# A change to a kernel

A Trainium2 kernel in raw Bass. Each change is traced through the code before it is run; then its result is given, and at the end why.

## The inputs

From the reference program:

~~~python
D_MODEL = 1024
BATCH = 1
SEQ = 128
DEPTH = 1
DEC_BATCH = 1
DEC_SEQ = 256
PAST_LEN = 128
GRID_W = 64
N_HEADS = 16
QK_NOPE_DIM = 64
QK_ROPE_DIM = 32
V_DIM = 64
Q_LORA = 384
KV_LORA = 256
ROPE_BASE = 10000.0
Q_BLOCK = 128
ATTN_SCALE = 1.0 / math.sqrt(QK_NOPE_DIM + QK_ROPE_DIM)
CONV_C = D_MODEL
CONV_K = 31
CONV_PAD = CONV_K // 2
N_EXPERTS = 64
TOP_K = 8
N_GROUPS = 8
TOPK_GROUPS = 4
EXPERT_FF = 256
ROUTED_SCALE = 2.5
EPS = 1e-6
N_MOD = 6
IN_COLS = Q_LORA + KV_LORA + QK_ROPE_DIM + 2 * CONV_C + 2 * D_MODEL
SPLITS = [Q_LORA, Q_LORA + KV_LORA, Q_LORA + KV_LORA + QK_ROPE_DIM,
          Q_LORA + KV_LORA + QK_ROPE_DIM + 2 * CONV_C]
kernel_name = "hybrid_mla_conformer_moe_dit_step"
_drawn_inputs = setup_inputs
def setup_inputs(seed: int = 0) -> dict:
    key = jax.random.key(seed)
    ks = iter(jax.random.split(key, 40))
    def nrm(shape, scale=1.0):
        return jax.random.normal(next(ks), shape, jnp.float32) * scale
    def gain(shape):
        return 1.0 + 0.05 * jax.random.normal(next(ks), shape, jnp.float32)
    L, D = DEPTH, D_MODEL
    return {
        'x_prompt': nrm((BATCH, SEQ, D)),
        'x_sample': nrm((DEC_BATCH, DEC_SEQ, D)),
        'cache_ckv': nrm((DEC_BATCH, L, PAST_LEN, KV_LORA)),
        'cache_krope': nrm((DEC_BATCH, L, PAST_LEN, QK_ROPE_DIM)),
        'c': nrm((DEC_BATCH, D)),
        'c_ctx': nrm((D,)),
        'mod_w': nrm((L, D, N_MOD * D), 0.5 * D ** -0.5),
        'mod_b': nrm((L, N_MOD * D), 0.02),
        'norm1_g': gain((L, D)),
        'w_in': nrm((L, D, IN_COLS), D ** -0.5),
        'q_norm_g': gain((L, Q_LORA)),
        'w_uq': nrm((L, Q_LORA, N_HEADS * (QK_NOPE_DIM + QK_ROPE_DIM)), Q_LORA ** -0.5),
        'kv_norm_g': gain((L, KV_LORA)),
        'w_ukv': nrm((L, KV_LORA, N_HEADS * (QK_NOPE_DIM + V_DIM)), KV_LORA ** -0.5),
        'w_o_attn': nrm((L, N_HEADS * V_DIM, D), (N_HEADS * V_DIM) ** -0.5),
        'conv_w': nrm((L, CONV_K, CONV_C), CONV_K ** -0.5),
        'conv_b': nrm((L, CONV_C), 0.02),
        'conv_ln_g': gain((L, CONV_C)),
        'conv_ln_b': nrm((L, CONV_C), 0.02),
        'w_pw2': nrm((L, CONV_C, D), CONV_C ** -0.5),
        'w_out': nrm((L, D, D), D ** -0.5),
        'norm2_g': gain((L, D)),
        'router_w': nrm((L, D, N_EXPERTS), D ** -0.5),
        'router_bias': nrm((L, N_EXPERTS), 0.01),
        'exp_w_gate': nrm((L, N_EXPERTS, D, EXPERT_FF), D ** -0.5),
        'exp_w_up': nrm((L, N_EXPERTS, D, EXPERT_FF), D ** -0.5),
        'exp_w_down': nrm((L, N_EXPERTS, EXPERT_FF, D), EXPERT_FF ** -0.5),
        'sh_w_gate': nrm((L, D, EXPERT_FF), D ** -0.5),
        'sh_w_up': nrm((L, D, EXPERT_FF), D ** -0.5),
        'sh_w_down': nrm((L, EXPERT_FF, D), EXPERT_FF ** -0.5),
        'final_g': gain((D,)),
    }
def setup_inputs(seed=0):
    import zlib
    import numpy as np
    out = dict(_drawn_inputs(seed))
    spreads = {}
    factors = {'cache_ckv': 3.012,
     'cache_krope': 4.772,
     'q_norm_g': 8.0,
     'conv_b': 4.098,
     'conv_ln_g': 2.872,
     'conv_ln_b': 4.268}
    for name, (base, spread) in spreads.items():
        noise = np.random.default_rng([zlib.crc32(name.encode()), seed]).standard_normal(out[name].shape)
        drawn = base * np.exp(spread * noise) if base else spread * noise
        out[name] = __import__('jax').numpy.asarray(drawn.astype(out[name].dtype))
    for name, factor in factors.items():
        out[name] = (out[name] * factor).astype(out[name].dtype)
    return out
~~~

## The kernel

This version passes the check below. Parts that the changes do not touch are left out, as marked.

~~~python
from contextlib import ExitStack
import concourse.bass as bass
from concourse import mybir
F32 = mybir.dt.float32
F32R = mybir.dt.float32r
I32 = mybir.dt.int32
ALU = mybir.AluOpType
ACT = mybir.ActivationFunctionType
AX = mybir.AxisListType.X
P = 128
D = 1024
KD = D // P
NT = 3
# ... lines 14 to 22 left out
CW = 400
# ... lines 24 to 33 left out
def constants():
# ... lines 35 to 42 left out
    parts["pick_rows"] = np.repeat(pick, P, axis=1)
# ... lines 44 to 50 left out
    at, n = {}, 0
    for k, v in parts.items():
        at[k] = (n, n + v.shape[1])
        n += v.shape[1]
    return np.concatenate([np.asarray(v, np.float32) for v in parts.values()], axis=1), at
def front_items():
# ... lines 57 to 64 left out
    it += [("pw2", j) for j in range(4)]
# ... lines 66 to 68 left out
def psum_groups():
# ... lines 70 to 90 left out
        if 2 <= h < H + 2:
            g += [("pT", h - 2, 0), ("pT", h - 2, 1)]
# ... lines 93 to 101 stand in the diff
        g += [("shgu", t)]
    g += [("pos",), ("list", 0), ("list", 1)]
# ... lines 104 to 108 left out
def hybrid_step(nc, x_prompt, x_sample, cache_ckv, cache_krope, c, c_ctx, mod_w, mod_b, norm1_g, w_in,
                q_norm_g, w_uq, kv_norm_g, w_ukv, w_o_attn, conv_w, conv_b, conv_ln_g, conv_ln_b, w_pw2,
                w_out, norm2_g, router_w, router_bias, exp_w_gate, exp_w_up, exp_w_down,
                sh_w_gate, sh_w_up, sh_w_down, final_g, consts, at,
# ... lines 113 to 119 left out
    with ExitStack() as ctx:
        base = 16512
        def sb(name, shape, off_kb, dt=F32):
            return nc.alloc_sbuf_tensor_at(name, shape, dt, offset=base + int(off_kb * 1024))
        def sem(name):
            return ctx.enter_context(nc.semaphore(name))
        def dram(name, shape):
            return nc.dram_tensor(name, shape, F32, kind="Internal").ap()
# ... lines 128 to 131 left out
        A = 80
        CN = consts.shape[1]
        con = sb("con", [P, CN], A)
# ... lines 135 to 142 left out
        mx = sb("mx", [P, 2, 16], A + 7.25)
        rounds_f = sb("rounds_f", [P, 4], A + 7.5)
# ... lines 145 to 151 stand in the diff
        lat = sb("lat", [P, NT + 1, LATW], A + 65)
        sgc = sb("sgc", [P, 2, T], A + 75.5)
# ... lines 154 to 158 left out
        xn = sb("xn", [P, NT, D], A + 97)
        junk = sb("junk", [P, D], A + 117)
        vrow = sb("vrow", [P, P], A + 121)
        cwrow = sb("cwrow", [CK, D], A + 121.5)
# ... lines 163 to 185 left out
        g1 = sb("g1", [P, 2, D], A + 89)
        x1 = sb("x1", [P, NT, D], A + 97)
        xt = sb("xt", [P, 2, 512], A + 109)
# ... lines 189 to 195 stand in the diff
        h2l = sb("h2l", [P, KD, T], A + 109, F32R)
        R = A + 9
# ... lines 198 to 216 left out
        shy = sb("shy", [P, NT, D], A + 97)
# ... lines 218 to 220 left out
        xg = [sb(f"xg{i}", [P, D], A + 89 + 4 * i) for i in range(2)]
        xgh = [sb(f"xgh{i}", [P, KD, P], A + 109 + 8 * i, F32R) for i in range(2)]
        xgl = [sb(f"xgl{i}", [P, KD, P], A + 113 + 8 * i, F32R) for i in range(2)]
        ys = [sb(f"ys{i}", [P, D], A + 97 + 4 * i) for i in range(2)]
# ... lines 225 to 232 left out
        tx = [sb(f"tx{i}", [P, D], A + 81 + 4 * i) for i in range(2)]
        tg = sb("tg", [P, 2, D], A + 89)
        tsum = [sb(f"tsum{i}", [P, D], A + 97 + 4 * i) for i in range(2)]
        fgr = sb("fgr", [P, D], A + 105)
        tjunk = sb("tjunk", [P, 512], A + 109)
        tout = [sb(f"tout{i}", [P, D], A + 113 + 4 * i) for i in range(2)]
# ... lines 239 to 245 stand in the diff
            a, b = at[name]
            return con[0:rows, a:b]
        ident, before, ones, iota = (cst_of(n) for n in ("ident", "before", "ones", "iota"))
        cosv = cst_of("cos").rearrange("p (t a f) -> p t a f", t=2, a=2)
        sinv = cst_of("sin").rearrange("p (t a f) -> p t a f", t=2, a=2)
        token = cst_of("token")
        V_G1, V_CB, V_LG, V_LB, V_QG, V_C = 0, 8, 16, 24, 32, 35
# ... lines 253 to 259 stand in the diff
        act_seq, dve_seq, pool_seq = sem("act_seq"), sem("dve_seq"), sem("pool_seq")
        seq = {"a": 0, "v": 0, "p": 0}
        vt_done, cst_done = sem("vt_done"), sem("cst_done")
        ssq_done, rms_v, rms_a, rstd_done, xn_done = (sem(n) for n in ("ssq_done", "rms_v", "rms_a", "rstd_done", "xn_done"))
# ... lines 264 to 274 left out
        mod_done = sem("mod_done")
        ahi_done, alo_done = sem("ahi_done"), sem("alo_done")
        siga_in, sigc_in = sem("siga_in"), sem("sigc_in")
# ... lines 278 to 286 stand in the diff
        rsc_done, mask_done, rtab_done = sem("rsc_done"), sem("mask_done"), sem("rtab_done")
        shs_done, shh_done, shTh_done, shTl_done, shy_done = (
# ... lines 289 to 301 left out
        slots_in, tx_in, tail_in = [sem(f"slots_in{i}") for i in range(4)], [sem(f"tx_in{i}") for i in range(2)], sem("tail_in")
# ... lines 303 to 305 left out
        def link(eng, key, ins):
            s = {"a": act_seq, "v": dve_seq, "p": pool_seq}[key]
            seq[key] += 1
            ins.then_inc(s, 1)
            eng.wait_ge(s, seq[key])
        def got(eng, g):
            b, n = use[g]
            eng.wait_ge(filled[b], n + 1)
            return psum[b]
        def read_by(g):
            k = g[0]
            n = g[1] if len(g) > 1 else 0
            return {
                "vt": lambda: (vt_done, 1), "cw": lambda: (vt_done, 2), "mod": lambda: (mod_done, n + 1),
# ... lines 320 to 326 left out
                "uv": lambda: (v_done, 2 * n + g[2] + 1), "s": lambda: (exp_done, NT * n + g[2] + 1),
# ... lines 328 to 335 stand in the diff
                "shT": lambda: (shTl_done, n + 1), "shd": lambda: (shy_done, 2 * n + g[2] + 1),
            }[k]()
        halves = [n for n in items if n[0] in ("mod", "lat", "wout", "shgu") and n[-1] == 0]
        def wait_used(eng, i):
# ... lines 340 to 346 left out
            elif kind in ("gate", "wo", "pw2"):
# ... lines 348 to 381 left out
        def item_shape(n):
            return {"mod": (4, 512), "lat": (4, 336), "conv": (8, 256), "gate": (8, 256), "uq": (3, 512),
                    "uk": (2, 1024), "uv": (2, 1024), "wo": (8, 256), "pw2": (8, 256), "wout": (4, 512),
# ... lines 385 to 387 left out
            return tile[:, 0:k * w].rearrange("p (k n) -> p k n", k=k)
# ... lines 389 to 394 stand in the diff
        @block.sync
        def _(sp):
            sp.dma_start(con[:, :], consts).then_inc(rows_in, 16)
# ... lines 398 to 404 left out
            sp.dma_start(modr1[4:5, :], mod_b[:, 0:2048]).then_inc(biasrow1_in, 16)
            def src_of(n):
                kind = n[0]
                if kind == "mod":
                    _, b, h = n
                    return mod_w[0, 512 * h:512 * h + 512, 512 * b:512 * b + 512]
                if kind == "lat":
                    _, b, h = n
# ... lines 413 to 417 left out
                if kind in ("wo", "pw2"):
                    return {"wo": w_o_attn, "pw2": w_pw2}[kind][0, :, 256 * n[1]:256 * n[1] + 256]
                if kind == "wout":
                    _, b, h = n
                    return w_out[0, 512 * h:512 * h + 512, 512 * b:512 * b + 512]
                return None
            def load(i):
# ... lines 425 to 428 left out
                dst = cut(raw[s], n)
                src = src_of(n)
                if src is not None:
                    sp.dma_start(dst, src.rearrange("(k p) n -> p k n", p=P)).then_inc(raw_in[s], 16)
                elif n[0] == "conv":
                    j = n[1]
                    for half in range(2):
                        a = LATW + 1024 * half + P * j
                        sp.dma_start(dst[:, :, P * half:P * half + P],
                                     w_in[0, :, a:a + P].rearrange("(k p) n -> p k n", p=P)).then_inc(raw_in[s], 16)
                elif n[0] in ("uk", "uv"):
                    o = 0 if n[0] == "uk" else ND
                    w = w_ukv[0].rearrange("(k p) (h n) -> p k h n", p=P, h=H)
                    for k in range(2):
                        sp.dma_start(dst[:, k, :].rearrange("p (h n) -> p h n", h=H),
                                     w[:, k, :, o:o + ND]).then_inc(raw_in[s], 16)
                elif n[0] == "router":
                    sp.dma_start(dst, router_w[0].rearrange("(p k) n -> p k n", k=KD)).then_inc(raw_in[s], 16)
                elif n[0] == "shgu":
                    for w, src2 in enumerate((sh_w_gate, sh_w_up)):
                        v = src2[0].rearrange("(p k) n -> p k n", k=KD)[:, 4 * n[1]:4 * n[1] + 4, :]
                        sp.dma_start(dst[:, :, FF * w:FF * w + FF], v).then_inc(raw_in[s], 16)
                elif n[0] == "shd":
                    sp.dma_start(dst, sh_w_down[0].rearrange("(p k) n -> p k n", k=2)).then_inc(raw_in[s], 16)
# ... lines 453 to 456 left out
            sp.dma_start(gkv[:, :], kv_norm_g.partition_broadcast(P)).then_inc(small_in, 16)
            sp.dma_start(rbias[:, :], router_bias.partition_broadcast(P)).then_inc(small_in, 16)
            sp.dma_start(lat[:, 3, QL:QL + KVL], cache_ckv[0, 0]).then_inc(small_in, 16)
            sp.dma_start(kr[:, 3 * RD:4 * RD], cache_krope[0, 0]).then_inc(small_in, 16)
            for i in range(4, NI):
# ... lines 462 to 468 left out
                if items[i] == ("wout", 0, 1):
                    sp.wait_ge(pv_out, KD)
                    sp.wait_ge(m_done, 2 * KD)
                    sp.wait_ge(ml_done, KD)
                    sp.dma_start(x1[:, 0, :], x_prompt[0]).then_inc(xr_in, 16)
                    sp.dma_start(x1[:, 1:3, :], x_sample[0].rearrange("(t p) d -> p t d", p=P)).then_inc(xr_in, 16)
                    got(sp, ("pw2", 7))
                    sp.dma_start(g2row[:, :], norm2_g.partition_broadcast(P)).then_inc(g2row_in, 16)
# ... lines 477 to 522 left out
            for n in range(2 * NT):
                t, b = n // 2, n % 2
                if n >= 4:
                    sp.wait_ge(tsum_done, n - 3)
                sp.dma_start(slots[n % 4][:, 0:TOPK, :],
# ... lines 528 to 534 stand in the diff
                        sp.wait_ge(t2_done, 2 * (t - 1))
                    sp.dma_start(tx[t % 2][:, :], x1_d[:, t, :]).then_inc(tx_in[t % 2], 16)
            for t in range(NT):
                sp.wait_ge(y_done, t + 1)
                dst = y_prompt[0] if t == 0 else y_sample[0, (t - 1) * P:t * P, :]
                sp.dma_start(dst, tout[t % 2][:, :]).then_inc(y_out[t % 2], 16)
# ... lines 541 to 544 left out
        def _(pool):
# ... lines 546 to 553 left out
                                   hi[(i - NI) % NHL][:, :].bitcast(F32), ALU.subtract).then_inc(lo_done, 1)
            for i in LO_GATES:
# ... lines 556 to 572 stand in the diff
                pool.wait_ge(rtab_done, 1)
                pool.wait_ge(list_done, listed)
# ... lines 575 to 602 left out
        def _(act):
            def split(i):
# ... lines 605 to 611 left out
                act.activation(hi[(i - NI) % NHL][:, 0:k * w], raw[(i - NI) % NRAW][:, 0:k * w], ACT.Copy).then_inc(hi_done, 1)
            p = got(act, ("vt",))
            act.activation(vt[:, 0:51], p[:, 0:51], ACT.Copy).then_inc(vt_done, 1)
            act.wait_ge(vt_done, 1)
            link(act, "a", act.activation(silc[:, :], vt[:, V_C:V_C + 16], ACT.Silu))
            for cc in range(2):
                ins = act.activation(cst[:, :].rearrange("p (k r) -> p k r", r=4)[:, :, 2 * cc],
                                     silc[:, 8 * cc:8 * cc + 8], ACT.Copy)
                ins.then_inc(cst_done, 1)
            p = got(act, ("cw",))
            act.activation(cwt[:, :], p[:, 0:KD * CK], ACT.Copy).then_inc(vt_done, 1)
            split(0)
            split(1)
            def mod_rows(b, dst):
                g = ("mod", b)
                p = got(act, g)
                act.activation(dst, p[0:4, :], ACT.Copy).then_inc(mod_done, 1)
# ... lines 629 to 642 left out
            for c8 in range(KD):
                act.wait_ge(f_done, c8 + 1)
                act.activation(hTh[:, c8, :], ftmp[:, c8 % 2, :], ACT.Copy).then_inc(fhi_done, 1)
            for b in range(2):
                split(item_no[("lat", b, 0)] + 2)
                split(item_no[("lat", b, 1)] + 2)
                for t in range(NT):
                    p = got(act, ("lat", b, t))
                    act.activation(lat[:, t, 336 * b:336 * b + 336], p[:, 0:336], ACT.Copy).then_inc(lat_done, 1)
# ... lines 652 to 659 left out
            for j in range(KD):
# ... lines 661 to 665 left out
                if j == 1:
                    for k in range(3):
                        act.wait_ge(f_done, KD + k + 1)
                        act.activation(qnh[:, k, :], ftmp[:, k % 2, :], ACT.Copy).then_inc(fhi_done, 1)
                    for k in range(2):
                        p = got(act, ("ckT", k))
                        act.activation(ckh[:, k, :], p[:, :], ACT.Copy).then_inc(fhi_done, 1)
# ... lines 673 to 685 left out
            for b in range(3):
                split(item_no[("uq", b)] + 2)
                for t in range(NT):
                    p = got(act, ("uq", b, t))
                    act.activation(qtok[:, t, 512 * b:512 * b + 512], p[:, :], ACT.Copy).then_inc(qtok_done, 1)
# ... lines 691 to 696 left out
            act.activation(kT[ND:HD, 0, :], p[0:RD, :], ACT.Copy).then_inc(krT_done, 1)
            for i in range(8):
                p = got(act, ("uk", i))
                act.activation(kT[0:ND, 2 * i, :], p[0:ND, :], ACT.Copy).then_inc(kT_done, 1)
                act.activation(kT[0:ND, 2 * i + 1, :], p[ND:P, :], ACT.Copy).then_inc(kT_done, 1)
            for h in range(0, H, 2):
                p = got(act, ("qT", h))
                act.activation(qT[:, h, :], p[0:HD, 0:T], ACT.Copy).then_inc(qT_act, 1)
            split(item_no[("uv",)] + 2)
            for kt in range(4):
                for b in range(2):
                    p = got(act, ("uv", kt, b))
                    act.activation(V[:, kt, 512 * b:512 * b + 512], p[:, :], ACT.Copy).then_inc(v_done, 1)
# ... lines 710 to 719 left out
            for h in range(H + 4):
                if h < H:
                    exps(h)
                if h >= 4 and h % 2 == 0:
                    i = (h - 4) // 2
                    p = got(act, ("pv", i))
                    act.activation(aT[:, i, :], p[:, 0:T], ACT.Copy).then_inc(pv_out, 1)
                if h < H:
                    b = 4 + h // 2
                    split(item_no[("mod", b, h % 2)] + 2)
                    if h % 2 == 1:
                        mod_rows(b, modr2[0:4, 512 * (b - 4):512 * (b - 4) + 512])
                if 2 <= h < H + 2:
# ... lines 733 to 735 left out
                    act.activation(pT[:, 0:512], p[:, :], ACT.Copy).then_inc(pTv_done, 1)
                    p = got(act, ("pT", h - 2, 1))
                    act.activation(pT[:, 512:896], p[:, 0:384], ACT.Copy).then_inc(pTa_done, 1)
            act.wait_ge(pv_out, KD)
            for k in range(KD):
                act.activation(aTh[:, k, :], aT[:, k, :], ACT.Copy).then_inc(ahi_done, 1)
# ... lines 742 to 750 left out
            for k in range(KD):
# ... lines 752 to 758 left out
                act.activation(znh[:, k, :], zf[:, k % 2, :], ACT.Copy).then_inc(znh_done, 1)
            for j in (2, 3):
                split(item_no[("wo", j)] + 2)
            for j in range(4):
                split(item_no[("pw2", j)] + 2)
# ... lines 764 to 776 stand in the diff
            for t in range(NT):
                act.wait_ge(x1_done, NT + t + 1)
                if t:
                    act.wait_ge(ssq2_done, t)
# ... lines 781 to 787 stand in the diff
            split(item_no[("router",)] + 2)
            for t in range(NT):
# ... lines 790 to 796 left out
            def gate_up_hi(i, k, q):
# ... lines 798 to 802 left out
                dst = hi[s][:, :].rearrange("p (k w n) -> p k w n", w=2, k=4)
                act.activation(dst, src, ACT.Copy).then_inc(ghi_done, 1)
            def down_hi(i, k):
# ... lines 806 to 809 left out
                act.activation(hi[s][:, :], raw[s][:, :], ACT.Copy).then_inc(dhi_done, 1)
            def turn_hi(i, k):
# ... lines 812 to 815 left out
                for b in range(2):
                    act.activation(xgh[k % 2][:, 4 * b:4 * b + 4, :],
                                   psum[2 + b][:, :].rearrange("p (k n) -> p k n", k=4), ACT.Copy).then_inc(xgh_done, 1)
# ... lines 819 to 824 left out
            def hidden_hi(i, k):
# ... lines 826 to 829 left out
                act.activation(hdh[k % 2][:, :], psum[4][:, 0:FF], ACT.Copy).then_inc(hdh_done, 1)
            def rows_out(i, k):
# ... lines 832 to 835 left out
                act.activation(ys[k % 2][:, 0:512], psum[6][:, :], ACT.Copy)
                act.activation(ys[k % 2][:, 512:D], psum[7][:, :], ACT.Copy).then_inc(ys_done, 1)
# ... lines 838 to 855 left out
            for t in range(NT):
                p = got(act, ("shT", t))
                act.activation(shTh[:, t, :], p[:, 0:FF], ACT.Copy).then_inc(shTh_done, 1)
            act.wait_ge(x1_out, 16)
            act.wait_ge(h2_done, NT)
            for t in range(NT):
                for b in range(2):
# ... lines 863 to 869 stand in the diff
                for b in range(2):
# ... lines 871 to 879 left out
        def _(dve):
# ... lines 881 to 893 left out
            for cc in range(2):
                dve.tensor_tensor(cst[:, :].rearrange("p (k r) -> p k r", r=4)[:, :, 2 * cc + 1],
                                  silc[:, 8 * cc:8 * cc + 8],
                                  cst[:, :].rearrange("p (k r) -> p k r", r=4)[:, :, 2 * cc].bitcast(F32),
# ... lines 898 to 900 left out
            for i in range(8):
                split(i + 2)
                if i == 1:
                    dve.wait_ge(ssq_done, NT)
                    dve.tensor_scalar(stat[:, 4:7], stat[:, 0:3], 1.0 / D, EPS, ALU.mult, ALU.add).then_inc(rms_v, 1)
                if i == 3:
# ... lines 907 to 909 left out
                    for t in range(NT):
                        dve.tensor_scalar(xn[:, t, :], x[:, t, :], stat[:, 12 + t:13 + t], None, ALU.mult).then_inc(xn_done, 1)
# ... lines 912 to 914 left out
            for cc in range(2):
                dve.scalar_tensor_tensor(out=abv[:, 0, cc, :], in0=pv[:, 1, cc, :], scalar=1.0,
                                         in1=vt[:, V_G1:V_G1 + 8], op0=ALU.add, op1=ALU.mult).then_inc(ab1_done, 1)
            dve.tensor_copy(abv[:, 1, :, :], pv[:, 0, :, :]).then_inc(ab1_done, 1)
            dve.wait_ge(ab1_done, 3)
            for k in range(KD):
# ... lines 921 to 923 left out
                for cc, a, b in ((0, 0, TC), (1, TC, T)):
                    ins = dve.tensor_scalar(ftmp[:, k % 2, a:b], p[:, a:b], abv[:, 0, cc, k:k + 1],
                                            abv[:, 1, cc, k:k + 1], ALU.mult, ALU.add)
# ... lines 927 to 940 left out
            dve.tensor_scalar(stat[:, 27:30], stat[:, 19:22], 1.0 / KVL, EPS, ALU.mult, ALU.add).then_inc(rms_v, 1)
# ... lines 942 to 944 left out
            for t in range(NT):
                dve.tensor_scalar(lat[:, t, 0:QL], lat[:, t, 0:QL], stat[:, 32 + t:33 + t], None, ALU.mult).then_inc(latn_done, 1)
                dve.scalar_tensor_tensor(out=lat[:, t, QL:QL + KVL], in0=lat[:, t, QL:QL + KVL],
                                         scalar=stat[:, 35 + t:36 + t], in1=gkv[:, :],
                                         op0=ALU.mult, op1=ALU.mult).then_inc(latn_done, 1)
# ... lines 950 to 967 left out
            def conv(j, a, b):
                for k in range(a, b):
                    src, dst = zb[:, j + 1, k:k + CW], zb[:, j, 0:CW]
# ... lines 971 to 989 left out
            for j in range(KD):
# ... lines 991 to 998 left out
                if j == 1:
                    for k in range(3):
                        p = got(dve, ("qnT", k))
                        dve.wait_ge(flo_done, KD + k - 1)
                        dve.tensor_scalar(ftmp[:, k % 2, :], p[:, 0:T], vt[:, V_QG + k:V_QG + k + 1], None,
                                          ALU.mult).then_inc(f_done, 1)
# ... lines 1005 to 1038 left out
            for h in range(H + 1):
                if h < H:
                    for t in range(NT):
# ... lines 1042 to 1048 left out
                        dve.tensor_scalar(mx[:, h % 2, t:t + 1], mx[:, h % 2, 8 + t:9 + t], -SCALE, None,
                                          ALU.mult).then_inc(nmax_done, 1)
                if h >= 1:
# ... lines 1052 to 1054 left out
                    for t in range(NT):
                        a, w = (0, P) if t == 0 else (P + 384 * (t - 1), 384)
                        ins = dve.tensor_scalar(pr[:, hh % 3, a:a + w], pr[:, hh % 3, a:a + w],
                                                mx[:, hh % 2, 12 + t:13 + t], None, ALU.mult)
# ... lines 1059 to 1066 left out
            def gated(k):
                p = got(dve, ("wo", k))
                dve.tensor_tensor(m[:, k, :], p[:, 0:T], siga[:, k, :], ALU.mult).then_inc(m_done, 1)
            p = got(dve, ("mean",))
            dve.wait_ge(conv_step, steps[0])
            for k in range(KD):
                dve.scalar_tensor_tensor(out=zb[:, k, 0:CW], in0=p[:, 0:CW], scalar=-1.0 / D, in1=zb[:, k, 0:CW],
                                         op0=ALU.mult, op1=ALU.add).then_inc(cen_done, 1)
# ... lines 1075 to 1081 left out
            dve.tensor_scalar(sq[:, 0, :], p[:, 0:CW], 1.0 / D, EPS, ALU.mult, ALU.add).then_inc(lnv_done, 1)
            dve.wait_ge(lns_done, 1)
            link(dve, "v", dve.reciprocal(lnr[:, :], sq[:, 1, :]))
            for k in range(KD):
                dve.tensor_tensor(zb[:, k, 0:CW], zb[:, k, 0:CW], lnr[:, :], ALU.mult).then_inc(zn_done, 1)
# ... lines 1087 to 1100 left out
            for j in range(4):
                split(item_no[("pw2", j)] + 2)
                for k in (2 * j, 2 * j + 1):
                    p = got(dve, ("pw2", k))
                    link(dve, "v", dve.tensor_tensor(mt[:, k % 2, :], p[:, 0:T], sigc[:, k, :], ALU.mult))
# ... lines 1106 to 1119 stand in the diff
                dve.wait_ge(r2a, t + 1)
                link(dve, "v", dve.reciprocal(stat[:, 48 + t:49 + t], stat[:, 48 + t:49 + t]))
                v = h2p[:, t, :].rearrange("t (c p) -> t p c", c=KD)
                cc = cond_of(t)
                link(dve, "v", dve.scalar_tensor_tensor(out=v, in0=x1[:, t, :].rearrange("t (p c) -> t p c", c=KD),
                                                        scalar=stat[:, 48 + t:49 + t],
                                                        in1=a2[:, cc, :].rearrange("t (p c) -> t p c", c=KD),
# ... lines 1127 to 1133 stand in the diff
                for t in range(NT):
                    p = got(dve, ("wout", b, t))
                    cols = slice(512 * b, 512 * b + 512)
                    if NT * b + t >= 2:
                        dve.wait_ge(x1_done, NT * b + t - 1)
# ... lines 1139 to 1144 stand in the diff
            for k in range(KD):
                p = got(dve, ("h2T", k))
# ... lines 1147 to 1150 left out
            link(dve, "v", dve.tensor_tensor(rsel[:, :, :], rsc[:, :, :],
                                             rbias[:, :].unsqueeze(1).to_broadcast([P, NT, NE]), ALU.add))
# ... lines 1153 to 1157 left out
            link(dve, "v", dve.tensor_tensor(rgs[:, :, 0:NG], rg8[:, :, :, 0], rg8[:, :, :, 1], ALU.add))
# ... lines 1159 to 1166 left out
            link(dve, "v", dve.tensor_scalar(rgm[:, :, :], rgm[:, :, :], -1e30, None, ALU.mult))
            selv = rsel[:, :, :].rearrange("p t (g e) -> p (t g) e", e=8)
            link(dve, "v", dve.tensor_tensor(selv, selv,
                                             rgm[:, :, :].rearrange("p t g -> p (t g)").unsqueeze(2)
                                             .to_broadcast([P, NT * NG, 8]), ALU.add))
# ... lines 1172 to 1179 left out
            for t in range(NT):
                ins = dve.tensor_tensor_scan(rrk[:, t, :], ones[:, 0:NE], rmsk[:, t, :], 0.0, ALU.mult, ALU.add)
            link(dve, "v", ins)
            link(dve, "v", dve.tensor_tensor(rrk[:, :, :], rrk[:, :, :], rmsk[:, :, :], ALU.subtract))
            link(dve, "v", dve.tensor_scalar(rgs[:, :, 0], token, float(TOPK), -float(NO_TOKEN), ALU.mult, ALU.add))
            link(dve, "v", dve.tensor_scalar(rgs[:, :, 1], token, -float(NO_TOKEN), None, ALU.add))
            per_token = [rgs[:, :, v:v + 1].to_broadcast([P, NT, NE]) for v in range(2)]
            dve.tensor_tensor(vals[:, :, 1, :], rrk[:, :, :], per_token[0], ALU.add)
            dve.tensor_scalar(rtmp[:, :, :], rmsk[:, :, :], 0.0, None, ALU.mult)
            link(dve, "v", dve.tensor_tensor(rsc[:, :, :], rsc[:, :, :], rmsk[:, :, :], ALU.mult))
            dve.tensor_tensor(vals[:, :, 0, :], rtmp[:, :, :], per_token[1], ALU.add)
            link(dve, "v", dve.tensor_reduce(rsum[:, :], rsc[:, :, :], AX, ALU.add))
            link(dve, "v", dve.reciprocal(rsum[:, :], rsum[:, :]))
            link(dve, "v", dve.scalar_tensor_tensor(out=rgate[:, :, :], in0=rsc[:, :, :], scalar=2.5,
                                                    in1=rsum[:, :].unsqueeze(2).to_broadcast([P, NT, NE]),
                                                    op0=ALU.mult, op1=ALU.mult))
            link(dve, "v", dve.tensor_copy(vals[:, :, 2, :], rgate[:, :, :]))
            dve.tensor_tensor(vals[:, :, 3, :], rgate[:, :, :], vals[:, :, 2, :].bitcast(F32), ALU.subtract)
            link(dve, "v", dve.tensor_scalar(rtmp[:, :, :], rmsk[:, :, :], -1000.0, 1000.0, ALU.mult, ALU.add))
            p = got(dve, ("pos",))
            for r in range(ROUNDS):
                ins = dve.scalar_tensor_tensor(out=pos3[:, :, NE * r:NE * r + NE],
                                               in0=p[:, 0:NT * NE].rearrange("p (t e) -> p t e", t=NT),
                                               scalar=float(-P * r), in1=rtmp[:, :, :], op0=ALU.add, op1=ALU.add)
# ... lines 1204 to 1213 left out
            def list_of(i, k):
# ... lines 1215 to 1223 left out
                dve.tensor_reduce(gsl[:, k % UNROLL:k % UNROLL + 1], p[:, 2:4], AX, ALU.add).then_inc(list_done, 1)
# ... lines 1225 to 1230 left out
            dve.tensor_scalar(rounds_i[:, :], rounds_f[:, 3:4], float(NE // UNROLL), -2.0, ALU.mult, ALU.add).then_inc(rtab_done, 1)
            for t in range(NT):
# ... lines 1233 to 1235 left out
                dve.tensor_tensor(shh[:, t, :], p[:, FF:2 * FF], shs[:, t, :], ALU.mult).then_inc(shh_done, 1)
# ... lines 1237 to 1262 left out
            def hidden(i, k):
# ... lines 1264 to 1267 left out
                dve.scalar_tensor_tensor(out=hd[k % 2][:, :], in0=psum[k % 2][:, FF:2 * FF],
                                         scalar=gsl[:, k % UNROLL:k % UNROLL + 1], in1=sg[:, :],
                                         op0=ALU.mult, op1=ALU.mult).then_inc(hd_done, 1)
# ... lines 1271 to 1300 left out
            def summed(n):
                t, b = n // 2, n % 2
                cols, cc, sl = slice(512 * b, 512 * b + 512), cond_of(t), slots[n % 4]
# ... lines 1304 to 1308 left out
                for w in (4, 2):
                    link(dve, "v", dve.tensor_tensor(sl[:, 0:w, :], sl[:, 0:w, :], sl[:, w:2 * w, :], ALU.add))
# ... lines 1311 to 1317 stand in the diff
            def normed(t):
                dve.wait_ge(tss_done, 2 * t + 2)
                link(dve, "v", dve.tensor_tensor(stat[:, 54 + t:55 + t], stat[:, 16 + 2 * t:17 + 2 * t],
                                                 stat[:, 17 + 2 * t:18 + 2 * t], ALU.add))
                dve.tensor_scalar(stat[:, 57 + t:58 + t], stat[:, 54 + t:55 + t], 1.0 / D, EPS, ALU.mult, ALU.add).then_inc(trv, 1)
# ... lines 1323 to 1326 left out
                dve.scalar_tensor_tensor(out=tout[t % 2][:, :], in0=tsum[t % 2][:, :], scalar=stat[:, 60 + t:61 + t],
                                         in1=fgr[:, :], op0=ALU.mult, op1=ALU.mult).then_inc(y_done, 1)
# ... lines 1329 to 1334 left out
        def _(pe):
            order = iter(groups)
            def begin(g):
                assert next(order) == g, g
                b, n = use[g]
                if n:
                    pe.wait_ge(*read_by(groups[8 * (n - 1) + b]))
                return psum[b]
            def end(g, ins):
                ins.then_inc(filled[use[g][0]], 1)
# ... lines 1345 to 1354 left out
            def mod_half(p, b, h):
# ... lines 1356 to 1362 left out
                else:
                    end(("mod", b), ins)
            pe.wait_ge(rows_in, 16 * 9)
            p = begin(("vt",))
            end(("vt",), turn(p[:, 0:51], vrow[0:51, :]))
            p = begin(("cw",))
            for k in range(KD):
                ins = turn(p[:, CK * k:CK * k + CK], cwrow[:, P * k:P * k + P])
            end(("cw",), ins)
            pe.wait_ge(cst_done, 4)
            for b in range(4):
                p = begin(("mod", b))
                for h in range(2):
                    mod_half(p, b, h)
            pe.wait_ge(mod_done, 4)
            pe.wait_ge(biasrow1_in, 16)
            p = begin(("modc",))
# ... lines 1380 to 1385 left out
            pe.wait_ge(xn_done, NT)
# ... lines 1387 to 1473 left out
            for h in range(H + 3):
                if h < H:
                    for t in range(NT):
                        keys = slice(0, P) if t == 0 else slice(P, 4 * P)
                        g = ("s", h, t)
                        p = begin(g)
                        end(g, pe.matmul(p[:, 0:keys.stop - keys.start], qT[:, h, P * t:P * t + P], kT[:, h, keys],
                                         start=True, stop=True))
                if h >= 3:
                    hh = h - 3
                    if hh % 2 == 0:
                        pv = begin(("pv", hh // 2))
# ... lines 1486 to 1494 left out
                    if hh % 2:
                        end(("pv", hh // 2), ins)
                    else:
                        ins.then_inc(pv_half, 1)
                if h < H:
                    if h % 2 == 0:
                        pmod = begin(("mod", 4 + h // 2))
                    mod_half(pmod, 4 + h // 2, h % 2)
                if 2 <= h < H + 2:
                    hh = h - 2
                    pe.wait_ge(prn_done, hh + 1)
                    pA = begin(("pT", hh, 0))
# ... lines 1507 to 1511 left out
                    end(("pT", hh, 0), ins)
                    pB = begin(("pT", hh, 1))
# ... lines 1514 to 1516 left out
                    end(("pT", hh, 1), turn(pB[:, 256:384], pr[:, hh % 3, 0:P]))
            pe.wait_ge(conv_step, KD * CK)
            p = begin(("mean",))
            for k in range(KD):
                ins = pe.matmul(p[:, 0:CW], ones, zb[:, k, 0:CW], start=(k == 0), stop=(k == KD - 1))
            end(("mean",), ins)
            pe.wait_ge(alo_done, KD)
            for j in range(4):
# ... lines 1525 to 1527 left out
                if j == 0:
                    p = begin(("var",))
# ... lines 1530 to 1534 left out
                    end(("var",), ins)
            pe.wait_ge(znl_done, KD)
            for j in range(4):
# ... lines 1538 to 1557 stand in the diff
                for h in range(2):
                    wh, wl = item(("wout", b, h))
                    for t in range(NT):
# ... lines 1561 to 1563 left out
                                      wh[:, k, :], wl[:, k, :], kk == 0, kk == 7)
                        if h:
# ... lines 1566 to 1572 stand in the diff
                for t in range(NT):
                    ins = turn(p[:, P * t:P * t + P], h2p[:, t, P * k:P * k + P])
                end(("h2T", k), ins)
            pe.wait_ge(h2l_done, KD)
            wh, wl = item(("router",))
            for t in range(NT):
                p = begin(("rt", t))
# ... lines 1580 to 1582 left out
                end(("rt", t), ins)
            ps = [begin(("shgu", t)) for t in range(NT)]
            def shared_half(h):
                wh, wl = item(("shgu", h))
                for t in range(NT):
# ... lines 1588 to 1591 left out
                    if h:
                        end(("shgu", t), ins)
# ... lines 1594 to 1597 left out
            p = begin(("pos",))
# ... lines 1599 to 1605 left out
            end(("pos",), ins)
            shared_half(1)
            def token_list(i, k):
# ... lines 1609 to 1611 left out
                if isinstance(j, int) and j < 2:
                    p = begin(("list", j))
# ... lines 1614 to 1620 left out
                if isinstance(j, int) and j < 2:
                    end(("list", j), ins)
# ... lines 1623 to 1626 left out
            for t in range(NT):
                pe.wait_ge(shh_done, t + 1)
                p = begin(("shT", t))
# ... lines 1630 to 1632 left out
                end(("shT", t), ins)
# ... lines 1634 to 1707 left out
def kernel(**inputs):
# ... lines 1709 to 1712 left out
    table, at = constants()
# ... lines 1714 to 1724 left out
~~~

## The check

Each version is built for the chip and then run in the instruction-level simulator with its race detector on. The run must end, and the outputs must be finite and agree with the reference within bounds. A version can fail by a data race, a semaphore race, a deadlock, NaN or inf, wrong values, a read of memory that it has not written, or a refusal by the build. The simulator fills memory that was never written with NaN and refuses most reads of bytes that still belong to an earlier tile. The race detector takes semaphore waits and drains, with what follows from them, as order. Queue order serves between TensorE's matmuls and transposes, except in the row-tile case below; on another engine it does not order a compute instruction's write after an earlier compute instruction's read, whatever the distance. It also counts as data races, when nothing orders them, two engines on one PSUM bank and 32-partition quadrant, reads included; two matmuls from different row tiles of one tiling mode into one bank and quadrant; and two Pool instructions in which different Q7 cores both read or both write the same 16 partitions, the cores being counted from each operand's start partition. A wait on an engine's compute instruction covers its earlier compute instructions. Most reads of SBUF or PSUM bytes last written under another tensor's name are refused, padding included.

## Change 1, to the kernel above

~~~diff
--- before.py
+++ after.py
@@ -93,9 +93,7 @@
     g += [("mean",), ("wo", 0), ("wo", 1), ("var",)]
     g += [("wo", j) for j in range(2, KD)]
     g += [("pw2", j) for j in range(KD)]
-    g += [("bc", v, c, b) for v in (2, 4, 3) for c in range(2) for b in range(2)]
     g += [("wout", b, t) for b in range(2) for t in range(NT)]
-    g += [("bc", 5, c, b) for c in range(2) for b in range(2)]
     g += [("h2T", c) for c in range(KD)]
     g += [("rt", t) for t in range(NT)]
     for t in range(NT):
@@ -145,7 +143,7 @@
         rounds_i = sb("rounds_i", [P, 1], A + 7.625, I32)
         kr = sb("kr", [P, 4 * RD], A + 8)
         x = sb("x", [P, NT, D], A + 9)
-        modr2 = sb("modr2", [5, 8 * 512], A + 9)
+        modr2 = sb("modr2", [4, 8 * 512], A + 9)
         zb = sb("zb", [P, 9, ZW], A + 25)
         hTh = sb("hTh", [P, KD, T], A + 41, F32R)
         hTl = sb("hTl", [P, KD, T], A + 53, F32R)
@@ -189,7 +187,6 @@
         g2row = sb("g2row", [P, D], A + 120)
         a2 = sb("a2", [P, 2, D], A + 25)
         b2 = sb("b2", [P, 2, D], A + 33)
-        g2 = sb("g2", [P, 2, D], A + 41)
         h2p = sb("h2p", [P, NT, D], A + 53)
         junk2 = sb("junk2", [P, D], A + 113)
         h2h = sb("h2h", [P, KD, T], A + 81, F32R)
@@ -239,7 +236,7 @@
         sig_d = dram("sig_d", [16, P, T])
         h2_d = dram("h2_d", [T, D])
         x1_d = dram("x1_d", [P, NT, D])
-        g2_d = dram("g2_d", [P, 2, D])
+        mod_d = dram("mod_d", [2, 4 * D])
         y_d = dram("y_d", [T * TOPK, D])
         sh_d = dram("sh_d", [P, NT, D])
         def cst_of(name, rows=P):
@@ -253,7 +250,7 @@
         small_in = sem("small_in")
         rows_in = sem("rows_in")
         x_in = sem("x_in")
-        biasrow1_in, biasrow2_in = sem("biasrow1_in"), sem("biasrow2_in")
+        biasrow1_in = sem("biasrow1_in")
         raw_in = [sem(f"raw_in{i}") for i in range(6)]
         hi_done, lo_done, half_used = sem("hi_done"), sem("lo_done"), sem("half_used")
         filled = [sem(f"bank_filled{i}") for i in range(8)]
@@ -278,9 +275,9 @@
         cen_done, sq_done, lnv_done, lns_done, zn_done, zf_done, znh_done, znl_done = (
             sem(n) for n in ("cen_done", "sq_done", "lnv_done", "lns_done", "zn_done", "zf_done", "znh_done", "znl_done"))
         m_done, mh_done, ml_done = sem("m_done"), sem("mh_done"), sem("ml_done")
-        xr_in, g2row_in, bc_a, bc_v = sem("xr_in"), sem("g2row_in"), sem("bc_a"), sem("bc_v")
+        xr_in, g2row_in = sem("xr_in"), sem("g2row_in")
+        mod_rows_out, g1_in, a2_in, b2_in = (sem(n) for n in ("mod_rows_out", "g1_in", "a2_in", "b2_in"))
         x1_done, ssq2_done, r2v, r2a, h2_done = (sem(n) for n in ("x1_done", "ssq2_done", "r2v", "r2a", "h2_done"))
-        spill_out = sem("spill_out")
         x1_out = sem("x1_out")
         h2d_out = sem("h2d_out")
         h2h_done, h2l_done = sem("h2h_done"), sem("h2l_done")
@@ -328,8 +325,6 @@
                 "pT": lambda: (pTa_done if g[2] else pTv_done, n + 1), "pv": lambda: (pv_out, n + 1),
                 "wo": lambda: (m_done, n + 1), "mean": lambda: (cen_done, KD), "var": lambda: (lnv_done, 1),
                 "pw2": lambda: (m_done, KD + n + 1),
-                "bc": lambda: (bc_v, 2 * g[2] + g[3] + 1) if n == 4 else
-                (bc_a, {2: 0, 3: 4, 5: 8}[n] + 2 * g[2] + g[3] + 1),
                 "wout": lambda: (x1_done, NT * n + g[2] + 1), "h2T": lambda: (h2l_done, n + 1),
                 "rt": lambda: (rsc_done, n + 1), "shgu": lambda: (shh_done, n + 1),
                 "pos": lambda: (rtab_done, 1), "list": lambda: (list_done, n + 1),
@@ -389,6 +384,8 @@
         def hl(n):
             i = (item_no[n] - NI) % NHL
             return cut(hi[i], n), cut(lo[i], n)
+        def mod_row(v, cc):
+            return mod_d[1 - cc, D * (v - 2):D * (v - 1)].rearrange("(a n) -> a n", a=1)
         def cond_of(t):
             return 0 if t == 0 else 1
         block = ctx.enter_context(nc.Block())
@@ -528,7 +525,8 @@
                              rows[t * P:(t + 1) * P, :, 512 * b:512 * b + 512]).then_inc(slots_in[n % 4], 16)
                 sp.dma_start(slots[n % 4][:, TOPK, :], sh_d[:, t, 512 * b:512 * b + 512]).then_inc(slots_in[n % 4], 16)
                 if n == 0:
-                    sp.dma_start(tg[:, :, :], g2_d).then_inc(tail_in, 16)
+                    for cc in range(2):
+                        sp.dma_start(tg[:, cc, :], mod_row(5, cc).partition_broadcast(P)).then_inc(tail_in, 16)
                     sp.dma_start(fgr[:, :], final_g.rearrange("(a n) -> a n", a=1).partition_broadcast(P)).then_inc(tail_in, 16)
                 if b == 0:
                     if t >= 2:
@@ -556,17 +554,30 @@
                 split(i)
             pool.wait_ge(krT_done, 1)
             pool.tensor_copy(kT[ND:HD, 1:H, :], kT[ND:HD, 0:1, :].to_broadcast([RD, H - 1, 512])).then_inc(krep_done, 1)
-            pool.wait_ge(xn_done, NT)
-            pool.dma_start(modr2[4:5, :], mod_b[:, 2048:6144]).then_inc(biasrow2_in, 16)
+            for cc in range(2):
+                pool.dma_start(mod_d[cc:cc + 1, :], mod_b[:, 2048:6144]).then_inc(mod_rows_out, 16)
             for i in LO_MODS:
                 split(i)
+            pool.wait_ge(mod_rows_out, 32)
+            pool.wait_ge(mod_done, 12)
+            for part in range(2):
+                for cc in range(2):
+                    pool.dma_start(mod_d[cc:cc + 1, :], modr2[2 * cc + part:2 * cc + part + 1, :], accum_op=ALU.add,
+                                   max_dma_last_dim=4096).then_inc(mod_rows_out, 16)
+                pool.wait_ge(mod_rows_out, 64 + 32 * part)
+            pool.wait_ge(m_done, 2 * KD)
+            for cc in range(2):
+                pool.dma_start(g1[:, cc, :], mod_row(2, cc).partition_broadcast(P)).then_inc(g1_in, 16)
+            got(pool, ("pw2", 7))
+            for cc in range(2):
+                pool.dma_start(a2[:, cc, :], mod_row(4, cc).partition_broadcast(P)).then_inc(a2_in, 16)
+            for cc in range(2):
+                pool.dma_start(b2[:, cc, :], mod_row(3, cc).partition_broadcast(P)).then_inc(b2_in, 16)
             pool.wait_ge(x1_done, 2 * NT)
             pool.dma_start(x1_d, x1[:, :, :]).then_inc(x1_out, 16)
             for t in range(NT):
                 pool.wait_ge(h2_done, t + 1)
                 pool.dma_start(h2_d[t * P:(t + 1) * P, :], h2p[:, t, :]).then_inc(h2d_out, 16)
-            pool.wait_ge(bc_a, 12)
-            pool.dma_start(g2_d, g2[:, :, :]).then_inc(spill_out, 16)
             def gather(i, k):
                 j = i * UNROLL + k
                 listed, turned = value(pool, j + 1), value(pool, j - 1)
@@ -764,13 +775,6 @@
                 for k in (2 * j, 2 * j + 1):
                     act.wait_ge(m_done, KD + k + 1)
                     act.activation(mh[:, k, :], m[:, k, :], ACT.Copy).then_inc(mh_done, 1)
-            def rows_of(v, dst):
-                for cc in range(2):
-                    for b in range(2):
-                        p = got(act, ("bc", v, cc, b))
-                        act.activation(dst[:, cc, 512 * b:512 * b + 512], p[:, :], ACT.Copy).then_inc(bc_a, 1)
-            rows_of(2, g1)
-            rows_of(3, b2)
             for b in range(2):
                 split(item_no[("wout", b, 0)] + 2)
                 split(item_no[("wout", b, 1)] + 2)
@@ -781,7 +785,6 @@
                 act.activation(junk2[:, :], x1[:, t, :], ACT.Square, accum_out=stat[:, 40 + t:41 + t]).then_inc(ssq2_done, 1)
                 act.wait_ge(r2v, t + 1)
                 act.activation(stat[:, 48 + t:49 + t], stat[:, 44 + t:45 + t], ACT.Sqrt).then_inc(r2a, 1)
-            rows_of(5, g2)
             for k in range(KD):
                 p = got(act, ("h2T", k))
                 act.activation(h2h[:, k, :], p[:, 0:T], ACT.Copy).then_inc(h2h_done, 1)
@@ -863,7 +866,6 @@
                     p = got(act, ("shd", t, b))
                     act.activation(shy[:, t, 512 * b:512 * b + 512], p[:, :], ACT.Copy).then_inc(shy_done, 1)
             turn_hi(0, 0)
-            act.wait_ge(spill_out, 16)
             act.wait_ge(sh_out, 16)
             in_order(act, step)
             for t in range(NT):
@@ -1106,14 +1108,14 @@
                     dve.tensor_tensor(m[:, k, :], m[:, k, :], mt[:, k % 2, :], ALU.add).then_inc(m_done, 1)
                     dve.wait_ge(mh_done, k + 1)
                     dve.tensor_tensor(ml[:, k, :], m[:, k, :], mh[:, k, :].bitcast(F32), ALU.subtract).then_inc(ml_done, 1)
-            dve.wait_ge(g2row_in, 16)
-            for cc in range(2):
-                for b in range(2):
-                    g = ("bc", 4, cc, b)
-                    p = got(dve, g)
-                    dve.scalar_tensor_tensor(out=a2[:, cc, 512 * b:512 * b + 512], in0=p[:, :], scalar=1.0,
-                                             in1=g2row[:, 512 * b:512 * b + 512], op0=ALU.add,
-                                             op1=ALU.mult).then_inc(bc_v, 1)
+            def scales2():
+                dve.wait_ge(g2row_in, 16)
+                dve.wait_ge(a2_in, 32)
+                for cc in range(2):
+                    ins = dve.scalar_tensor_tensor(out=a2[:, cc, :], in0=a2[:, cc, :], scalar=1.0, in1=g2row[:, :],
+                                                   op0=ALU.add, op1=ALU.mult)
+                link(dve, "v", ins)
+                dve.wait_ge(b2_in, 32)
             def normed2(t):
                 dve.wait_ge(ssq2_done, t + 1)
                 dve.tensor_scalar(stat[:, 44 + t:45 + t], stat[:, 40 + t:41 + t], 1.0 / D, EPS, ALU.mult, ALU.add).then_inc(r2v, 1)
@@ -1127,7 +1129,7 @@
                                                         op0=ALU.mult, op1=ALU.mult))
                 dve.tensor_tensor(v, v, b2[:, cc, :].rearrange("t (p c) -> t p c", c=KD), ALU.add).then_inc(h2_done, 1)
             dve.wait_ge(xr_in, 32)
-            dve.wait_ge(bc_a, 8)
+            dve.wait_ge(g1_in, 32)
             for b in range(2):
                 split(item_no[("wout", b, 0)] + 2)
                 split(item_no[("wout", b, 1)] + 2)
@@ -1139,6 +1141,8 @@
                     u = (NT * b + t) % 2
                     link(dve, "v", dve.tensor_tensor(xt[:, u, :], p[:, :], g1[:, cond_of(t), cols], ALU.mult))
                     dve.tensor_tensor(x1[:, t, cols], x1[:, t, cols], xt[:, u, :], ALU.add).then_inc(x1_done, 1)
+                    if b == 0 and t == 2:
+                        scales2()
                     if b and t:
                         normed2(t - 1)
             normed2(NT - 1)
@@ -1311,7 +1315,7 @@
                 link(dve, "v", dve.tensor_tensor(ts, sl[:, 0, :], sl[:, 1, :], ALU.add))
                 dve.tensor_tensor(ts, ts, sl[:, TOPK, :], ALU.add).then_inc(tsum_done, 1)
                 dve.wait_ge(tsum_done, n + 1)
-                dve.wait_ge(tail_in, 32)
+                dve.wait_ge(tail_in, 48)
                 link(dve, "v", dve.tensor_tensor(ts, ts, tg[:, cc, cols], ALU.mult))
                 dve.wait_ge(tx_in[t % 2], 16 * (t // 2 + 1))
                 dve.tensor_tensor(ts, ts, tx[t % 2][:, cols], ALU.add).then_inc(t2_done, 1)
@@ -1538,20 +1542,6 @@
                 wh, wl = item(("pw2", j))
                 for b in range(2):
                     by_channel(("pw2", 2 * j + b), wh, wl, P * b, znh, znl)
-            pe.wait_ge(mod_done, 12)
-            pe.wait_ge(biasrow2_in, 16)
-            a, _ = at["pick_rows"]
-            def rows_of(v):
-                for cc in range(2):
-                    for b in range(2):
-                        g = ("bc", v, cc, b)
-                        p = begin(g)
-                        o = D * (v - 2) + 512 * b
-                        end(g, pe.matmul(p[:, :], con[0:5, a + P * cc:a + P * cc + P], modr2[0:5, o:o + 512],
-                                         start=True, stop=True))
-            rows_of(2)
-            rows_of(4)
-            rows_of(3)
             pe.wait_ge(ml_done, KD)
             for b in range(2):
                 ps = [begin(("wout", b, t)) for t in range(NT)]
@@ -1566,7 +1556,6 @@
                             end(("wout", b, t), ins)
                     if not h:
                         ins.then_inc(half_used, 1)
-            rows_of(5)
             pe.wait_ge(h2_done, NT)
             for k in range(KD):
                 p = begin(("h2T", k))
~~~

### Trace

1. Hunks in order.
 - `psum_groups`: 12 "bc" groups leave before "wout", 4 after it.
 - `modr2` shrinks from 5 rows to 4, and `g2` at A+41 goes.
 - DRAM `g2_d` is replaced by `mod_d` [2, 4096].
 - Semaphores `biasrow2_in`, `bc_a`, `bc_v`, `spill_out` leave; `mod_rows_out`, `g1_in`, `a2_in`, `b2_in` arrive. The number stays the same.
 - The "bc" entry leaves `read_by`, and helper `mod_row` is added.
 - SP: `tg` is loaded by two broadcasts, and `tail_in` becomes 48.
 - Pool: bias into `mod_d`, four accumulating DMAs, then six broadcasts into `g1`, `a2`, `b2`; the `g2_d` store goes.
 - ACT: the `rows_of` calls and the `spill_out` wait go.
 - DVE: `scales2` replaces the bc loop, and `g1_in` replaces `bc_a`.
 - PE: `rows_of` goes, with its waits on `mod_done` and `biasrow2_in`.

2. Do later banks still match fixed uses such as `psum[2 + b]`? Before "wout" 12 groups vanish, so "wout" moves by 4 banks (mod 8). From "h2T" on, 16 are gone, which is 0 mod 8. Later groups keep their banks, with n lower by 2, and `got` and `begin` both take n from `use`. Hidden loop counts cannot be checked on the page.

3. Bank reuse by hand. "wout" (0,0) follows "pw2" 0..7, so its predecessor in the bank is "pw2" 0, read when `m_done` reaches 9. "wout" (1,2), sixth, follows "pw2" 5 (`m_done` 14). "h2T" 0 follows "pw2" 6 (15), "h2T" 1 follows "pw2" 7 (16), "h2T" 2 follows "wout" (0,0) (`x1_done` 1) and "h2T" 7 follows "wout" (1,2) (`x1_done` 6). All are reached before `pe.wait_ge(h2_done, NT)` lets "h2T" start. The three accumulators of one `b` are on three different banks.

4. Does the sum in `mod_d` hold the right terms? `cst` has column 2*cc for the rounded part and 2*cc+1 for the remainder, so `modr2` rows 2cc and 2cc+1 belong to condition cc of `silc`. The DMAs add `modr2[2 * cc + part]` into `mod_d[cc]`, over bias `mod_b[:, 2048:6144]`. ACT writes `modr2[0:4, 512 * (b - 4)...]` for b = 4..11, so all 4096 columns of the four rows are written, under this name. The old fifth row has no reader left among the printed lines.

5. `mod_row` takes `mod_d[1 - cc, ...]`. Here condition 0 is the prompt (`cond_of`), which uses `c_ctx`. If `V_C` holds `c` first and `c_ctx` second, row 1 is the prompt's, and the flip is right. The loads of `vrow` and the `pick` table are left out; the name `V_C` suits that order, but the printed lines do not prove it. Columns: v = 2, 3, 4, 5 give offsets 0, 1024, 2048, 3072, which are gate, shift, scale, gate. `a2` gets 4, `b2` gets 3, `tg` gets 5, as before.

6. Are the accumulates ordered? Bias: two DMAs, 32, and `pool.wait_ge(mod_rows_out, 32)`. Part 0: two more, 64, wait `64 + 32 * 0`. Part 1: 96, wait 96. The Trainium skill's DMA page warns that an accumulate beside another access of the same bytes loses writes; within a part the two go to different rows, and between parts the full count is awaited. Every wait equals the total issued so far, so no partial count can satisfy it. Accumulation is issued from Pool, the software path that the same page requires.

7. Operand legality. A source row starts at partition 0..3, and DMA has no quadrant rule here. 4096 fp32 form a 16 KiB run with `max_dma_last_dim=4096`. The DMA page gives 2048 as the inline adder's element limit on trn2; whether that argument counts bytes or elements, and how the builder cuts the row, is not shown. This remains a doubt, not a finding. The two-dimensional sources [1, D] have the form that `final_g.rearrange(...)` already has.

8. `modr2` is read after `pool.wait_ge(mod_done, 12)`: 4 early and 8 late calls of `mod_rows`, 12. Its bytes, A+9..A+25, are later used by R tensors. The reads end at 96, before Pool issues `g1`, and DVE waits `g1_in` 32 before the "wout" work that leads to "h2T" and routing. Ordered. The dropped `xn_done` wait protected row 4 over `x`; the bias now goes to DRAM.

9. `g1` at A+89..A+97 is written after `m_done` 16. That increment follows the DVE read of "pw2" 7, hence every "wo" and "pw2" matmul and the ACT and DVE writes feeding them. DVE then waits `g1_in` 32. Could a last `ml` subtraction still read `m` there? The old ACT write of `g1` had no `ml_done` behind it either, and waited on `m_done` 16 through the `mh` copies. The offset of `m` is left out, but the `x1` load at A+97 is what waits `ml_done`.

10. `a2` and `b2` at A+25..A+41 lie over `zb` (A+25). `zb` is read by DVE, ACT and the "mean" matmuls before `znl_done`; PE waits `znl_done` KD before "pw2". Pool has waited `m_done` 16 and `got(pool, ("pw2", 7))`, so `zb` is dead. `m` is filled during "wo" while `zb` lives, so it cannot lie there. `got` on Pool only waits; no PSUM operand appears.

11. Can this deadlock? DVE reaches `scales2` at b = 0, t = 2, needing `g2row_in`, `a2_in` 32, `b2_in` 32. Pool needs `mod_done` 12 and `m_done` 16, all produced earlier by ACT and DVE; the low-part splits of `LO_MODS` precede the wait. SP's `g2row` waits "pw2" 7 only. PE may run ahead into "wout" b = 1 without waiting on `scales2`. No cycle.

12. `scales2` itself: `a2` in place, same access pattern, two instructions (cc 0, 1), the second linked, which covers the first. `normed2(0)` comes at b = 1, t = 1, after that link and after `b2_in`. `g2row` (A+120..124) is read before `h2l` (to A+121) is written, with that link between.

13. Removed waits. `bc_a` 8 ordered `xt` and `x1`; `xr_in` 32 still carries `ml_done` KD, and `g1_in` the rest. `spill_out` guarded `g2` and its DRAM copy `g2_d`, which have both gone. ACT's first `junk2` write waits `x1_done` 4, later than the old bc reads.

14. Tail: three DMAs raise `tail_in` to 48 and DVE waits 48. SP reads `mod_d` long after count 96, through the chain Pool, `g1_in`, DVE, SP. No writer of `mod_d` follows.

15. Weighing: no certain fault appears. Doubts, in order, are the builder's handling of the 4096-element accumulate, the unseen row order behind `1 - cc`, and hidden overlays. The riskiest new access is the read of `mod_d` for `g1`, closed by `pool.wait_ge(mod_rows_out, 64 + 32 * part)` at 96. The forecast is a pass.

Verdict before the run: it passes the check (chance of passing: 79 in 100).

### Result

The version passed the check. It also gave the right result on a Trainium2 chip.

## Why change 1 passed

A near version deadlocked:

~~~text
DeadlockException: Deadlock detected!
simulate(): machine quiescent with 23 timeline(s) still parked — deadlock:
  core 0 I-1713: parked on SemWait { wait: SyncWait { sync_type: semaphore, id: 120, ant_name: Some("bank_filled7"), wait_mode: sem_ge_imm, wait_value: Some(14), wait_reg: None }, receive_overhead_ns: 8 }
  core 0 I-285: parked on SemWait { wait: SyncWait { sync_type: semaphore, id: 111, ant_name: Some("lo_done"), wait_mode: sem_ge_imm, wait_value: Some(36), wait_reg: None }, receive_overhead_ns: 0 }
[cut]
~~~

From that version to this one:

~~~diff
--- before.py
+++ after.py
@@ -557,4 +557,6 @@
             for cc in range(2):
                 pool.dma_start(mod_d[cc:cc + 1, :], mod_b[:, 2048:6144]).then_inc(mod_rows_out, 16)
+            for i in LO_MODS:
+                split(i)
             pool.wait_ge(mod_rows_out, 32)
             pool.wait_ge(mod_done, 12)
@@ -572,6 +574,4 @@
             for cc in range(2):
                 pool.dma_start(b2[:, cc, :], mod_row(3, cc).partition_broadcast(P)).then_inc(b2_in, 16)
-            for i in LO_MODS:
-                split(i)
             pool.wait_ge(x1_done, 2 * NT)
             pool.dma_start(x1_d, x1[:, :, :]).then_inc(x1_out, 16)
~~~

The version holds. The added Pool code could most easily have broken at `pool.wait_ge(mod_done, 12)`, which stalls Pool's queue until ACT has copied all twelve "mod" groups. PE builds those groups from high and low weight parts. Pool itself makes some of the low parts in `for i in LO_MODS: split(i)`, whose subtraction ends in `.then_inc(lo_done, 1)`.

Here that loop stands before `pool.wait_ge(mod_rows_out, 32)` and `pool.wait_ge(mod_done, 12)`, so Pool waits only for results whose inputs it has already supplied.

The near version put the loop after the `b2` broadcasts. Pool then waited for "mod" groups that needed low parts from its own later instructions: a cycle. The message fits. I-285 is parked on `lo_done` at 36, and I-1713 on `bank_filled7` at 14. The engines are not named; likely a consumer waits for the bank. The two versions differ only in the loop's place.

The rule comes from the code: an engine must issue what a wait depends on before that wait. The members of `LO_MODS` and most of `split` are left out; their role follows from the names, the increment and the message. The chip gave the right result too.

The trace in hindsight. Step 11 decided it: "the low-part splits of `LO_MODS` precede the wait."

Step 11 also holds a false phrase: "SP's `g2row` waits "pw2" 7 only". SP first waits `pv_out` KD, `m_done` 2 * KD and `ml_done` KD. All lie upstream of `scales2`, so no cycle follows.

Step 13 misassigns `bc_a` 8. It stood for the finished `g1` and `b2`, and `g1_in` now carries only `g1`, while `b2_in`, awaited in `scales2`, carries `b2`. Its phrase "later than the old bc reads" also fails for "bc" 5, which ACT read after the `junk2` loop. Neither slip changes the verdict.

The result settles the doubt of step 7 about the 4096-element accumulate and that of step 5 about `1 - cc`, on these inputs. Steps 8, 9 and 10 leaned on left-out offsets of `R` tensors and `m`, and step 5 on left-out row loads. Step 9 closed the `ml` question partly through what the old code did.

To carry over. When a wait for a whole phase is added to a queue that also produces operands for that phase, check that every such producer instruction on that queue is issued before the wait.
